# A change to a kernel

A Trainium2 kernel in Tile. Each change is traced through the code before it is run; then its result is given, and at the end why.

## The inputs

From the reference program:

~~~python
D_MODEL = 1024
BATCH = 1
SEQ = 512
DEPTH = 2
N_MIXERS = 2
EPS = 1e-6
ATTN_HEADS = 16
ATTN_KV_HEADS = 4
ATTN_HEAD_DIM = D_MODEL // ATTN_HEADS
ATTN_GROUP = ATTN_HEADS // ATTN_KV_HEADS
WINDOW = 128
BLOCK = 128
ROPE_THETA = 500000.0
ROPE_DIM = ATTN_HEAD_DIM // 4
Q_W = ATTN_HEADS * ATTN_HEAD_DIM
KV_W = ATTN_KV_HEADS * ATTN_HEAD_DIM
MEM_LEN = 256
MEM_HEADS = 4
MEM_HEAD_DIM = 128
MEM_W = MEM_HEADS * MEM_HEAD_DIM
LRU_WIDTH = D_MODEL
LRU_BLOCKS = 8
LRU_BLOCK_DIM = LRU_WIDTH // LRU_BLOCKS
LRU_C = 8.0
CONV_WIDTH = 4
CONV_LEFT = (CONV_WIDTH - 1) // 2
ATTN_IN_W = Q_W + 2 * KV_W + MEM_W
LRU_IN_W = 2 * LRU_WIDTH + MEM_W
MIX_OUT_W = Q_W + MEM_W
D_FF = 4 * D_MODEL
NEG = -1e30
kernel_name = "hybrid_window_gqa_rglru_memxattn_encoder"
_drawn_inputs = setup_inputs
def setup_inputs(seed: int = 0) -> dict:
    key = jax.random.key(seed)
    ks = jax.random.split(key, 24)
    n_attn = (DEPTH + N_MIXERS - 1) // N_MIXERS
    n_lru = DEPTH // N_MIXERS
    f32 = jnp.float32
    def nrm(k, shape, scale):
        return jax.random.normal(k, shape, f32) * scale
    u = jax.random.uniform(ks[20], (n_lru, 2, LRU_WIDTH), f32, minval=0.9, maxval=0.999)
    s = u ** (1.0 / LRU_C)
    lam = jnp.log(s) - jnp.log1p(-s)
    positions = (jnp.arange(SEQ, dtype=jnp.int32)[None, :]
                 + jax.random.randint(ks[21], (BATCH, 1), 0, 1024, dtype=jnp.int32))
    return {
        "x": nrm(ks[0], (BATCH, SEQ, D_MODEL), 1.0),
        "mem": nrm(ks[1], (BATCH, MEM_LEN, D_MODEL), 1.0),
        "positions": positions,
        "mix_norm": 1.0 + nrm(ks[2], (DEPTH, D_MODEL), 0.05),
        "mlp_norm": 1.0 + nrm(ks[3], (DEPTH, D_MODEL), 0.05),
        "mem_norm": 1.0 + nrm(ks[4], (D_MODEL,), 0.05),
        "final_norm": 1.0 + nrm(ks[5], (D_MODEL,), 0.05),
        "w_mem_kv": nrm(ks[6], (DEPTH, D_MODEL, 2 * MEM_W), D_MODEL ** -0.5),
        "w_out": nrm(ks[7], (DEPTH, MIX_OUT_W, D_MODEL), MIX_OUT_W ** -0.5),
        "w_up": nrm(ks[8], (DEPTH, D_MODEL, D_FF), D_MODEL ** -0.5),
        "w_down": nrm(ks[9], (DEPTH, D_FF, D_MODEL), D_FF ** -0.5),
        "attn_w_in": nrm(ks[10], (n_attn, D_MODEL, ATTN_IN_W), D_MODEL ** -0.5),
        "attn_sinks": nrm(ks[11], (n_attn, ATTN_HEADS), 0.5),
        "lru_w_in": nrm(ks[12], (n_lru, D_MODEL, LRU_IN_W), D_MODEL ** -0.5),
        "lru_conv_w": nrm(ks[13], (n_lru, CONV_WIDTH, LRU_WIDTH), CONV_WIDTH ** -0.5),
        "lru_conv_b": nrm(ks[14], (n_lru, LRU_WIDTH), 0.02),
        "lru_wa": nrm(ks[15], (n_lru, 2, LRU_BLOCKS, LRU_BLOCK_DIM, LRU_BLOCK_DIM), LRU_BLOCK_DIM ** -0.5),
        "lru_ba": nrm(ks[16], (n_lru, 2, LRU_WIDTH), 0.02),
        "lru_wx": nrm(ks[17], (n_lru, 2, LRU_BLOCKS, LRU_BLOCK_DIM, LRU_BLOCK_DIM), LRU_BLOCK_DIM ** -0.5),
        "lru_bx": nrm(ks[18], (n_lru, 2, LRU_WIDTH), 0.02),
        "lru_lambda": lam,
    }
def setup_inputs(seed=0):
    import zlib
    import numpy as np
    out = dict(_drawn_inputs(seed))
    spreads = {}
    factors = {'mem_norm': 8.0,
     'attn_sinks': 24.929,
     'lru_ba': 64.0,
     'lru_bx': 61.561,
     'lru_conv_b': 3.362}
    for name, (base, spread) in spreads.items():
        noise = np.random.default_rng([zlib.crc32(name.encode()), seed]).standard_normal(out[name].shape)
        drawn = base * np.exp(spread * noise) if base else spread * noise
        out[name] = __import__('jax').numpy.asarray(drawn.astype(out[name].dtype))
    for name, factor in factors.items():
        out[name] = (out[name] * factor).astype(out[name].dtype)
    return out
~~~

## The kernel

This version passes the check below. Parts that the changes do not touch are left out, as marked.

~~~python
from contextlib import ExitStack
import numpy as np
import concourse.bass as bass
import concourse.tile as tile
from concourse import mybir
from concourse._compat import with_exitstack
F32 = mybir.dt.float32
F32R = mybir.dt.float32r
I32 = mybir.dt.int32
AF = mybir.ActivationFunctionType
ALU = mybir.AluOpType
AX = mybir.AxisListType.X
PSUM = bass.MemoryType.PSUM
EPS = 1e-6
NEG = -1e30
S = 512
M = 256
D = 1024
KD = D // 128
NT = S // 128
MAGIC = 12582912.0
TWO_PI = 2.0 * np.pi
PI_BELOW = 3.141592
N_WTS = 208
C_MIX, C_MLP, C_MEM, C_FIN = 0, 16, 32, 40
C_CW, C_CB, C_BA, C_BX, C_LAM = 48, 80, 88, 104, 120
C_FREQ, C_SIGN, C_HPI, C_END = 136, 137, 138, 139
AHEAD_W = 250
AHEAD_E = 300
AHEAD_R = 60
AHEAD_T = 60
RAWS = 10
FIN_AT = 5
PRODUCTS = (1, 6, 7, 5, 3, 2, 4)
def two_pi_parts():
    parts, rest = [], TWO_PI
    for _ in range(3):
        e = np.floor(np.log2(rest)) - 6
        p = np.floor(rest / 2.0 ** e) * 2.0 ** e
        parts.append(float(p))
        rest -= p
    parts.append(float(np.float32(rest)))
    return parts
@with_exitstack
def trunk(ctx: ExitStack, tc, xT_d, memT_d, wts_d, cols_d, ident_d, mask_d, pos_d, sink_d, outT_d, out_d, order):
    nc = tc.nc
    V, A, T = nc.vector, nc.scalar, nc.tensor
    const = ctx.enter_context(tc.tile_pool(name="const", bufs=1))
    wp = ctx.enter_context(tc.tile_pool(name="wp", bufs=3))
    P = nc.gpsimd
    st = ctx.enter_context(tc.tile_pool(name="st", bufs=2))
    ps_m = ctx.enter_context(tc.tile_pool(name="ps_m", bufs=3, space=PSUM))
    ps_a = ctx.enter_context(tc.tile_pool(name="ps_a", bufs=2, space=PSUM))
    cols = const.tile([128, C_END], F32, name="cols")
    ident = const.tile([128, 128], F32, name="ident")
    ones = const.tile([128, 128], F32, name="ones")
    mask = const.tile([128, 384], F32, name="mask")
    sink = const.tile([128, 16], F32, name="sink")
    nsink = const.tile([128, 16], F32, name="nsink")
    m_bc = const.tile([128, M], F32, name="m_bc")
    m_col = const.tile([128, 2], F32, name="m_col")
    xall = const.tile([128, KD, S], F32, name="xT")
    xT = [xall[:, c] for c in range(KD)]
    def ahead(n):
        return tc.high_priority(offset=n)
    def col(i):
        return cols[:, i:i + 1]
    fetched = []
    def load_w(*key):
        if fetched:
            return split_w(*fetched.pop(0), key)
        return split_w(*fetch_w(), key)
    def fetch_w(pool=None):
        raw = (pool or wp).tile([128, 1024], F32, tag="raw", name="raw")
        nc.sync.dma_start(out=raw, in_=wts_d[fetch_n[0]])
        fetch_n[0] += 1
        return (raw,)
    fetch_n = [0]
    def split_w(raw, key):
        order.append(key)
        h = wp.tile([128, 1024], F32R, tag="wh", name="wh")
        l = wp.tile([128, 1024], F32R, tag="wl", name="wl")
        with ahead(AHEAD_W):
            A.copy(out=h, in_=raw)
            V.tensor_tensor(out=l, in0=raw, in1=h.bitcast(F32), op=ALU.subtract)
        return h, l
    def mm3(out, lhsT, rhs, start, stop):
        T.matmul(out, lhsT=lhsT[0], rhs=rhs[0], start=start, stop=False)
        T.matmul(out, lhsT=lhsT[0], rhs=rhs[1], start=False, stop=False)
        T.matmul(out, lhsT=lhsT[1], rhs=rhs[0], start=False, stop=stop)
    def part(pair, *idx):
        return (pair[(slice(None), 0) + idx], pair[(slice(None), 1) + idx])
    def wcol(w, i, n=128):
        return (w[0][:, i * n:(i + 1) * n], w[1][:, i * n:(i + 1) * n])
    def tok(t):
        return slice(t * 128, (t + 1) * 128)
    def mtile(n=S, name="mm"):
        return ps_m.tile([128, n], F32, tag="mm", name=name)
    def split(dst, src):
        A.copy(out=dst[0], in_=src)
        V.tensor_tensor(out=dst[1], in0=src, in1=dst[0].bitcast(F32), op=ALU.subtract)
    def split_scaled(dst, src, g):
        A.activation(out=dst[0], in_=src, func=AF.Copy, scale=g)
        V.scalar_tensor_tensor(out=dst[1], in0=src, scalar=g, in1=dst[0].bitcast(F32),
                               op0=ALU.mult, op1=ALU.subtract)
    def add_square(acc, src, first):
        if first:
            A.activation(out=acc, in_=src, func=AF.Square)
        else:
            sq = st.tile([128, S], F32, tag="sq", name="sq")[:, :src.shape[-1]]
            A.activation(out=sq, in_=src, func=AF.Square)
            V.tensor_tensor(out=acc, in0=acc, in1=sq, op=ALU.add)
    def rstd_of(acc, n, bc, pool=None):
        with ahead(AHEAD_R):
            r = rstd_cols([acc], n)
            nt = n // 128
            dg = (pool or st).tile([128, 4, 128], F32, tag="dg" if pool else "sq", name="dg")
            for t in range(nt):
                V.tensor_scalar(out=dg[:, t, :], in0=ident, scalar1=r[:, t:t + 1], scalar2=None, op0=ALU.mult)
            pb = ps_a.tile([128, S], F32, tag="pv", name="ps_bc", bufs=1)
            T.matmul(pb[:, :n], lhsT=ones, rhs=dg[:, :nt, :].rearrange("p t c -> p (t c)"), start=True, stop=True)
            A.copy(out=bc, in_=pb[:, :n])
        return r
    def rstd_cols(accs, n):
        nt = n // 128
        ps = ps_a.tile([128, S], F32, tag="pv", name="ps_ss", bufs=1)
        for t in range(nt):
            for i, acc in enumerate(accs):
                T.matmul(ps[:, t:t + 1], lhsT=acc[:, tok(t)], rhs=ones[:, 0:1], start=i == 0, stop=i == len(accs) - 1)
        v = st.tile([128, 4], F32, tag="v", name="v")[:, :nt]
        q = st.tile([128, 4], F32, tag="q", name="q")[:, :nt]
        r = st.tile([128, 4], F32, tag="r", name="r")[:, :nt]
        V.tensor_scalar(out=v, in0=ps[:, :nt], scalar1=1.0 / D, scalar2=EPS, op0=ALU.mult, op1=ALU.add)
        A.activation(out=q, in_=v, func=AF.Sqrt)
        V.reciprocal(out=r, in_=q)
        V.scalar_tensor_tensor(out=q, in0=r, scalar=-0.5, in1=r, op0=ALU.mult, op1=ALU.mult)
        V.tensor_tensor(out=q, in0=q, in1=v, op=ALU.mult)
        V.scalar_tensor_tensor(out=r, in0=q, scalar=1.5, in1=r, op0=ALU.add, op1=ALU.mult)
        return r
    def norm_in(pool, gcol):
        h = []
        acc = st.tile([128, S], F32, tag="acc", name="acc", bufs=1)
        for c in range(KD):
            t = pool.tile([128, 2, S], F32R, tag="h", name="h", bufs=KD)
            split_scaled(part(t), xT[c], col(gcol + c))
            add_square(acc, xT[c], c == 0)
            h.append(t)
        bc = st.tile([128, S], F32, tag="bc", name="bc", bufs=1)
        return h, rstd_of(acc, S, bc), bc
    def norm_full(pool, gcol):
        acc = st.tile([128, S], F32, tag="acc", name="acc", bufs=1)
        for c in range(KD):
            add_square(acc, xT[c], c == 0)
        bc = st.tile([128, S], F32, tag="bc", name="bc", bufs=1)
        rstd_of(acc, S, bc)
        h = []
        for c in range(KD):
            x = st.tile([128, S], F32, tag="sq", name="xn")
            V.scalar_tensor_tensor(out=x, in0=xT[c], scalar=col(gcol + c), in1=bc, op0=ALU.mult, op1=ALU.mult)
            t = pool.tile([128, 2, S], F32R, tag="h", name="h", bufs=KD)
            split(part(t), x)
            h.append(t)
        return h
    def proj(w, h, name):
        ps = mtile(S, name)
        for k in range(KD):
            mm3(ps, wcol(w, k), part(h[k]), k == 0, k == KD - 1)
        return ps
    def add_x(c, ps, cut=slice(0, S)):
        with ahead(AHEAD_E):
            V.tensor_tensor(out=xT[c][:, cut], in0=xT[c][:, cut], in1=ps, op=ALU.add)
    def w_out_group(l, row, o):
        for n2 in range(4):
            w = load_w("o", f"w_out{l}", row, n2 * 256)
            for n in range(2):
                ps = mtile(S, "ps_o")
                for k in range(4):
                    mm3(ps, wcol(w, n * 4 + k), part(o[k]), k == 0, k == 3)
                add_x(n2 * 2 + n, ps)
    def load_mem(pool, bufs=KD):
        raws, hs = [], []
        for c in range(KD):
            raw = pool.tile([128, M], F32, tag="mraw", name="mraw", bufs=bufs)
            nc.sync.dma_start(out=raw, in_=memT_d[c])
            raws.append(raw)
        for c in range(KD):
            t = pool.tile([128, 2, M], F32R, tag="memH", name="memH", bufs=KD)
            split_scaled(part(t), raws[c], col(C_MEM + c))
            hs.append(t)
        return raws, hs
    def mkv_tiles(pool):
        return ([pool.tile([128, 2, M], F32R, tag="mkh", name="mkh", bufs=4) for _ in range(4)],
                [pool.tile([128, 2, S], F32R, tag="mvh", name="mvh", bufs=2) for _ in range(2)])
    def mem_kv(l, pool, memH, mkh, mvh, stats=None, after_load=lambda: None):
        for i in range(4):
            w = load_w("s", f"w_mem{l}", i * 128)
            after_load()
            ps = ps_a.tile([128, M], F32, tag=("sc", "pt")[i % 2], name="ps_mk")
            for k in range(KD):
                mm3(ps, wcol(w, k), part(memH[k]), k == 0, k == KD - 1)
            if i == 0 and stats:
                stats()
            t = pool.tile([128, M], F32, tag="mkf", name="mkf", bufs=2)
            with ahead(AHEAD_E):
                V.tensor_tensor(out=t, in0=ps, in1=m_bc, op=ALU.mult)
            split(part(mkh[i]), t)
        for i in range(2):
            ps = [mtile(256, "ps_mv") for _ in range(2)]
            for half in range(2):
                w = load_w("m", f"w_mem{l}", half * 512, 512 + i * 256)
                after_load()
                for t in range(2):
                    for k in range(4):
                        mm3(ps[t], part(memH[half * 4 + k], tok(t)), wcol(w, k, 256), half == 0 and k == 0,
                            half == 1 and k == 3)
            for t in range(2):
                with ahead(AHEAD_E):
                    split_scaled(part(mvh[t], slice(i * 256, (i + 1) * 256)), ps[t], m_col[:, t:t + 1])
    def mem_attn(pool, w_in, col0, mkh, mvh, h, bc, o, bufs=2):
        for hd in range(4):
            ps = proj(load_w("s", w_in, col0 + hd * 128), h, "ps_mq")
            q = pool.tile([128, 2, S], F32R, tag="mq", name="mq", bufs=2)
            if bc is None:
                split_scaled(part(q), ps, 128.0 ** -0.5)
            else:
                qf = pool.tile([128, S], F32, tag="mqf", name="mqf", bufs=2)
                V.scalar_tensor_tensor(out=qf, in0=ps, scalar=128.0 ** -0.5, in1=bc, op0=ALU.mult, op1=ALU.mult)
                split(part(q), qf)
            p = pool.tile([128, NT, M], F32, tag="mp", name="mp", bufs=2)
            nm = pool.tile([128, NT], F32, tag="mnm", name="mnm", bufs=2)
            sm = pool.tile([128, NT], F32, tag="msm", name="msm", bufs=2)
            for g in range(2):
                sc = ps_a.tile([128, 2, M], F32, tag="sc", name="sc")
                for t2 in range(2):
                    mm3(sc[:, t2, :], part(q, tok(g * 2 + t2)), part(mkh[hd]), True, True)
                V.tensor_reduce(out=nm[:, g * 2:g * 2 + 2], in_=sc, axis=AX, op=ALU.max, negate=True)
                for t2 in range(2):
                    t = g * 2 + t2
                    A.activation(out=p[:, t, :], in_=sc[:, t2, :], func=AF.Exp, bias=nm[:, t:t + 1], scale=1.0,
                                 accum_out=sm[:, t:t + 1])
            V.reciprocal(out=sm, in_=sm)
            for t in range(NT):
                A.activation(out=p[:, t, :], in_=p[:, t, :], func=AF.Copy, scale=sm[:, t:t + 1])
            op = ps_a.tile([128, S], F32, tag="pv", name="pv", bufs=1)
            for m in range(2):
                pt = ps_a.tile([128, S], F32, tag="pt", name="pt")
                for t in range(NT):
                    T.transpose(pt[:, tok(t)], p[:, t, tok(m)], ident)
                ptr = pool.tile([128, 2, S], F32R, tag="mpt", name="mpt", bufs=2)
                split(part(ptr), pt)
                mm3(op, part(mvh[m], tok(hd)), part(ptr), m == 0, m == 1)
            split(part(o[hd]), op)
    class Quad:
        def __init__(self, pool, mat, k0, n0, first=False):
            self.a, self.pool, self.first = {}, pool, first
            self.key = ("q", mat, k0, n0)
        def raw(self, i, j):
            if (i, j) not in self.a:
                t = fetch_w(None if self.first or (i, j) == (0, 1) else self.pool)[0]
                order.append(self.key + (i, j))
                self.a[i, j] = t
            return self.a[i, j]
        def operand(self, i):
            a = self.raw
            if i == 1:
                a(0, 0), a(1, 0), a(1, 1)
                op = split_raw(a(0, 0))
                with ahead(AHEAD_W):
                    P.tensor_tensor(out=a(0, 0), in0=a(0, 0), in1=a(1, 0), op=ALU.add)
                    self.n = self.pool.tile([128, 1024], F32, tag="raw", name="wsum")
                    P.tensor_tensor(out=self.n, in0=a(0, 0), in1=a(1, 1), op=ALU.add)
            elif i == 6:
                op = split_raw(self.n)
                a(0, 1)
                with ahead(AHEAD_W):
                    P.tensor_tensor(out=a(1, 0), in0=a(1, 0), in1=a(1, 1), op=ALU.add)
            elif i == 7:
                op = split_raw(a(0, 0))
            elif i == 5:
                op = split_raw(a(1, 0))
                with ahead(AHEAD_W):
                    P.tensor_tensor(out=self.n, in0=self.n, in1=a(0, 1), op=ALU.add)
            else:
                op = split_raw({3: self.n, 2: a(0, 1), 4: a(1, 1)}[i])
            return op
    def split_raw(raw):
        h = wp.tile([128, 1024], F32R, tag="wh", name="wh")
        l = wp.tile([128, 1024], F32R, tag="wl", name="wl")
        with ahead(AHEAD_W):
            A.copy(out=h, in_=raw)
            V.tensor_tensor(out=l, in0=raw, in1=h.bitcast(F32), op=ALU.subtract)
        return h, l
    def blocks_of(pool):
        return {n: pool.tile([128, 4, 256], F32, tag=f"b{n}", name=f"b{n}", bufs=1) for n in (11, 12, 21, 22, 0)}
    def activations(pool, tag, b, bufs):
        def factor(i, fine=False):
            t = pool.tile([128, 2, 4, 256], F32R, tag=tag, name=tag, bufs=bufs)
            src = b[{1: 11, 6: 0, 7: 12, 5: 11, 3: 22, 2: 21, 4: 0}[i]]
            with ahead(AHEAD_T):
                if i == 4:
                    V.tensor_tensor(out=b[0], in0=b[0], in1=b[21], op=ALU.subtract)
                for k in (((0, 2), (2, 4)) if i == 1 else ((0, 4),)):
                    k = slice(*k)
                    h, l, x = t[:, 0, k], t[:, 1, k], src[:, k]
                    if i == 6:
                        A.activation(out=h, in_=x, func=AF.Copy, scale=-1.0)
                        V.scalar_tensor_tensor(out=l, in0=x, scalar=-1.0, in1=h.bitcast(F32), op0=ALU.mult,
                                               op1=ALU.subtract)
                    else:
                        split((h, l), x)
                if i == 1:
                    V.tensor_tensor(out=b[11], in0=b[11], in1=b[12], op=ALU.subtract)
                    V.tensor_tensor(out=b[0], in0=b[22], in1=b[11], op=ALU.add)
                    V.tensor_tensor(out=b[12], in0=b[22], in1=b[12], op=ALU.subtract)
            return t
        return factor
    def seven(quads, factor, taken):
        x, y, z = {}, {}, {}
        for i in PRODUCTS:
            t = factor(i)
            for q, w in enumerate(quads):
                wh, wl = w.operand(i)
                if i in (1, 2, 7):
                    {1: x, 2: y, 7: z}[i][q] = seven_bank()
                bank = (x if i in (1, 6, 5, 3) else y if i == 2 else z)[q]
                for p in range(2):
                    out = bank[:, p * 256:(p + 1) * 256]
                    for k in range(4):
                        c = slice((p * 4 + k) * 128, (p * 4 + k + 1) * 128)
                        first, last = i in (1, 2, 7) and p == 0 and k == 0, p == 1 and k == 3
                        T.matmul(out, lhsT=wh[:, c], rhs=t[:, 0, k], start=first, stop=False,
                                 skip_group_check=True)
                        T.matmul(out, lhsT=wh[:, c], rhs=t[:, 1, k], start=False, stop=False,
                                 skip_group_check=True)
                        T.matmul(out, lhsT=wl[:, c], rhs=t[:, 0, k], start=False, stop=last,
                                 skip_group_check=True)
                with ahead(AHEAD_E):
                    taken(q, i, bank.rearrange("p (a t) -> p a t", a=2))
    n_bank = [0]
    def seven_bank():
        n_bank[0] += 1
        if n_bank[0] % 5 < 3:
            return mtile(S, "ps_7")
        return ps_a.tile([128, S], F32, tag=("sc", "pt")[n_bank[0] % 2], name="ps_7")
    HALVES = (slice(0, 256), slice(256, 512))
    def mlp(l, extra=None):
        hpm = tc.tile_pool(name=f"hm{l}", bufs=7, side="right")
        hm = hpm.__enter__()
        with tc.tile_pool(name=f"raws{l}", bufs=RAWS) as rp, tc.tile_pool(name=f"mlp{l}", bufs=2) as up:
            b = blocks_of(up)
            acc = st.tile([128, S], F32, tag="acc", name="acc", bufs=1)
            for c in range(KD):
                for t in range(2):
                    A.activation(out=b[(11, 12, 21, 22)[c % 2 * 2 + t]][:, c // 2], in_=xT[c][:, HALVES[t]],
                                 func=AF.Copy, scale=col(C_MLP + 8 * l + c))
                add_square(acc, xT[c], c == 0)
            bc = st.tile([128, S], F32, tag="bc", name="bc", bufs=1)
            make = activations(hm, "h7", b, 7)
            h = {}
            def h_of(i):
                if i not in h:
                    h[i] = make(i)
                    if i == 1:
                        rstd_of(acc, S, bc)
                return h[i]
            def emit_up(g):
                if g == 0:
                    for i in PRODUCTS:
                        h_of(i)
                b.update(blocks_of(up))
                def taken(q, i, bank):
                    k = slice(q * 2, q * 2 + 2)
                    if i in (1, 6):
                        A.copy(out=b[{1: 11, 6: 21}[i]][:, k], in_=bank)
                    elif i == 5:
                        A.copy(out=b[22][:, k], in_=bank)
                        finish(22, k, zs[q], True)
                    elif i == 7:
                        zs[q] = bank
                    else:
                        finish({3: 12, 2: 11, 4: 21}[i], k, bank, i != 3)
                def finish(n, k, bank, more):
                    u = b[n][:, k]
                    if more:
                        V.tensor_tensor(out=u, in0=bank, in1=u, op=ALU.add)
                        bank = u
                    half = bc[:, HALVES[n % 10 - 1]].rearrange("p (o t) -> p o t", o=1).to_broadcast([128, 2, 256])
                    V.scalar_tensor_tensor(out=u, in0=bank, scalar=0.0, in1=half,
                                           op0=ALU.max if n < 20 else ALU.min, op1=ALU.mult)
                    A.activation(out=u, in_=u, func=AF.Square)
                zs = {}
                seven([Quad(rp, f"w_up{l}", 0, g * 8 + q * 4, g + q == 0) for q in range(2)], h_of, taken)
            def emit_down(g):
                def taken(q, i, bank):
                    if i == 7:
                        zs[q] = bank
                    for n in {1: (11,), 6: (21,), 7: (), 5: (22, 220), 3: (12,), 2: (11,), 4: (21,)}[i]:
                        src = bank
                        if n == 220:
                            n, src = 22, zs[q]
                        i0 = q * 4 + n // 10 - 1
                        dst = xall[:, i0:i0 + 3:2, HALVES[n % 10 - 1]]
                        V.tensor_tensor(out=dst, in0=dst, in1=src, op=ALU.add if n < 20 else ALU.subtract)
                zs = {}
                seven([Quad(rp, f"w_down{l}", g * 1024, q * 4) for q in range(2)],
                      activations(up, "u7", b, 2), taken)
            def emit_last():
                with tc.tile_pool(name="last", bufs=4, side="right") as lp:
                    u = {}
                    for n in (11, 21, 12, 22):
                        u[n] = lp.tile([128, 2, 4, 256], F32R, tag="ul", name="ul")
                        for k in range(2):
                            k = slice(2 * k, 2 * k + 2)
                            split((u[n][:, 0, k], u[n][:, 1, k]), b[n][:, k])
                    def down(w, half):
                        ps = mtile(256, "ps_d")
                        for k in range(KD):
                            mm3(ps, wcol(w, k), part(u[(11, 21)[k % 2] + half], k // 2), k == 0, k == KD - 1)
                        return ps
                    acc = st.tile([128, S], F32, tag="acc", name="acc", bufs=1)
                    for c in range(5):
                        w = load_w("s", f"w_down{l}", c * 128, 3 * 1024)
                        for half in range(2):
                            add_x(c, down(w, half), HALVES[half])
                        add_square(acc, xT[c], c == 0)
                    w = [load_w("s", f"w_down{l}", c * 128, 3 * 1024) for c in (5, 6, 7)]
                    for half in range(2):
                        cut = HALVES[half]
                        for c in (5, 6, 7):
                            add_x(c, down(w[c - 5], half), cut)
                            if half == 0 or c < 7:
                                add_square(acc[:, cut], xT[c][:, cut], False)
                        if half == 0:
                            final_first(acc, lp)
                    final_rest(acc, lp)
            for g in range(4):
                emit_up(g)
# ... lines 438 to 441 left out
                if g == 3 and l == 1:
                    emit_last()
                else:
                    emit_down(g)
    def final_first(acc, pool):
        cut = slice(0, 256)
        bc = pool.tile([128, 256], F32, tag="bcf", name="bcf")
        rstd_of(acc[:, cut], 256, bc, pool)
        for c in range(KD):
            V.scalar_tensor_tensor(out=xT[c][:, cut], in0=xT[c][:, cut], scalar=col(C_FIN + c), in1=bc,
                                   op0=ALU.mult, op1=ALU.mult)
            nc.sync.dma_start(out=outT_d[c], in_=xT[c][:, cut])
    def final_rest(acc, pool):
        cut = slice(256, S)
        sq = pool.tile([128, 256], F32, tag="bcf", name="sq7")
        A.activation(out=sq, in_=xT[7][:, cut], func=AF.Square)
        turned = [ps_a.tile([128, S], F32, tag=t, name="ps_out") for t in ("sc", "pt", "sc", "pt")]
        r = None
        for c in range(KD):
            A.activation(out=xT[c][:, cut], in_=xT[c][:, cut], func=AF.Copy, scale=col(C_FIN + c))
            if c == FIN_AT:
                r = rstd_cols([acc[:, cut], sq], 256)
            for t in range(2):
                T.transpose(turned[t * 2 + c // 4][:, tok(c % 4)], xT[c][:, tok(2 + t)], ident)
        for i in range(4):
            t, d = i // 2, i % 2
            o = pool.tile([128, S], F32, tag="fo", name="fo", bufs=4)
            if d == 0:
                A.activation(out=o, in_=turned[i], func=AF.Copy, scale=r[:, t:t + 1])
            else:
                V.tensor_scalar(out=o, in0=turned[i], scalar1=r[:, t:t + 1], scalar2=None, op0=ALU.mult)
            (nc.scalar if d == 0 else nc.sync).dma_start(out=out_d[tok(t), d * S:(d + 1) * S], in_=o)
    nc.gpsimd.memset(ones, 1.0)
    warm = const.tile([128, 1], F32, name="warm")
    A.activation(out=warm, in_=ones[:, 0:1], func=AF.Sqrt)
    nc.sync.dma_start(out=cols, in_=cols_d)
    nc.scalar.dma_start(out=ident, in_=ident_d)
    h_pool = tc.tile_pool(name="hp0", bufs=KD)
    hp = h_pool.__enter__()
    rope_pool = tc.tile_pool(name="ropet", bufs=2)
    rpt = rope_pool.__enter__()
    mkv_pool = tc.tile_pool(name="mkv0", bufs=1)
    kv0 = mkv_pool.__enter__()
    at_a = tc.tile_pool(name="at_a", bufs=1, side="right")
    ap = at_a.__enter__()
    mkh, mvh = mkv_tiles(kv0)
    with tc.tile_pool(name="memp", bufs=1) as mp:
        fetched.append(fetch_w())
        raws, memH = load_mem(mp)
        fetched.extend([fetch_w(), fetch_w()])
        x_left = list(range(KD))
        def load_x():
            if x_left:
                c = x_left.pop(0)
                nc.sync.dma_start(out=xT[c], in_=xT_d[c])
        def mem_stats():
            macc = mp.tile([128, M], F32, tag="macc", name="macc")
            for c in range(KD):
                add_square(macc, raws[c], c == 0)
            V.tensor_copy(out=m_col, in_=rstd_of(macc, M, m_bc))
        mem_kv(0, mp, memH, mkh, mvh, mem_stats, load_x)
    h, rcol, bc = norm_in(hp, C_MIX)
    om = ap.tile([128, 4, 2, S], F32R, tag="om", name="om")
    o_mem = [om[:, j] for j in range(4)]
    ma_pool = tc.tile_pool(name="ma0", bufs=2)
    mem_attn(ma_pool.__enter__(), "attn_in", 1536, mkh, mvh, h, bc, o_mem)
    nc.scalar.dma_start(out=mask, in_=mask_d)
    nc.scalar.dma_start(out=sink, in_=sink_d.partition_broadcast(128))
    V.tensor_scalar(out=nsink, in0=sink, scalar1=-1.0, scalar2=None, op0=ALU.mult)
    ck = rpt.tile([128, S], F32, name="ck", bufs=1)
    sk = rpt.tile([128, S], F32, name="sk", bufs=1)
    with tc.tile_pool(name="rope", bufs=1) as rp:
        posi = rp.tile([128, S], I32, name="posi")
        nc.sync.dma_start(out=posi, in_=pos_d.partition_broadcast(128))
        ang = rp.tile([128, S], F32, name="ang")
        kk = rp.tile([128, S], F32, name="kk")
        V.tensor_copy(out=ang, in_=posi)
        V.tensor_scalar(out=ang, in0=ang, scalar1=col(C_FREQ), scalar2=None, op0=ALU.mult)
        for unit in (4096.0, 1.0):
            V.tensor_scalar(out=kk, in0=ang, scalar1=1.0 / (TWO_PI * unit), scalar2=MAGIC, op0=ALU.mult, op1=ALU.add)
            V.tensor_scalar(out=kk, in0=kk, scalar1=-MAGIC, scalar2=None, op0=ALU.add)
            for p in two_pi_parts():
                V.scalar_tensor_tensor(out=ang, in0=kk, scalar=-p * unit, in1=ang, op0=ALU.mult, op1=ALU.add)
        V.tensor_scalar(out=ang, in0=ang, scalar1=PI_BELOW, scalar2=-PI_BELOW, op0=ALU.min, op1=ALU.max)
        A.activation(out=sk, in_=ang, func=AF.Sin)
        A.activation(out=ck, in_=ang, func=AF.Abs)
        A.activation(out=ck, in_=ck, func=AF.Sin, scale=-1.0, bias=col(C_HPI))
    V.scalar_tensor_tensor(out=sk, in0=sk, scalar=col(C_SIGN), in1=bc, op0=ALU.mult, op1=ALU.mult)
    V.tensor_tensor(out=ck, in0=ck, in1=bc, op=ALU.mult)
    HALF = (slice(0, 64), slice(64, 128))
    swap = [i ^ 8 for i in range(32)]
    ka, vv, qq = {}, {}, {}
    for g in range(2):
        for ab in range(2):
            ka[g, ab] = ap.tile([128, 2, S], F32R, tag="k", name="k", bufs=4)
    for t in range(NT):
        vv[t] = ap.tile([128, 2, 2, 192], F32R, tag="v", name="v", bufs=NT)
        nc.gpsimd.memset(vv[t][:, :, :, 64:128].bitcast(F32), 0.0)
    def rope(ps):
        t = rpt.tile([128, S], F32, tag="rt", name="rt")
        sh = rpt.tile([128, S], F32, tag="rs", name="rs")
        with ahead(AHEAD_E):
            V.tensor_tensor(out=t, in0=ps, in1=ck, op=ALU.mult)
            V.stream_shuffle(out=sh, in_=ps, mask=swap)
        V.tensor_tensor(out=sh, in0=sh, in1=sk, op=ALU.mult)
        V.tensor_tensor(out=t, in0=t, in1=sh, op=ALU.add)
        return t
    for g in range(2):
        t = rope(proj(load_w("s", "attn_in", 1024 + g * 128), h, "ps_k"))
        for ab in range(2):
            k, s = ka[g, ab], HALF[ab]
            for to in HALF:
                A.copy(out=k[to, 0], in_=t[s])
            for to in HALF:
                V.tensor_tensor(out=k[to, 1], in0=t[s], in1=k[s, 0].bitcast(F32), op=ALU.subtract)
    wv = [load_w("m", "attn_in", half * 512, 1280) for half in range(2)]
    for t in range(NT):
        ps = mtile(256, "ps_v")
        for k in range(KD):
            mm3(ps, part(h[k], tok(t)), wcol(wv[k // 4], k % 4, 256), k == 0, k == KD - 1)
        src = ps.rearrange("p (g a e) -> p g a e", g=2, a=2)
        for g in range(2):
            dst = [vv[t][:, i, g, :].rearrange("p (a e) -> p a e", a=3)[:, 0:3:2, :] for i in range(2)]
            with ahead(AHEAD_E):
                split_scaled(dst, src[:, g], rcol[:, t:t + 1])
    ma_pool.__exit__(None, None, None)
    mkv_pool.__exit__(None, None, None)
    at_b = tc.tile_pool(name="at_b", bufs=1, side="right")
    qp = at_b.__enter__()
    for g in range(2):
        for j in range(4):
            t = rope(proj(load_w("s", "attn_in", (g * 4 + j) * 128), h, "ps_q"))
            qq[g, j] = qp.tile([128, 2, S], F32R, tag="q", name="q", bufs=8)
            for ab in range(2):
                s, q = HALF[ab], qq[g, j][:, ab]
                A.copy(out=q[s], in_=t[s])
                V.tensor_tensor(out=q[HALF[1 - ab]], in0=t[s], in1=q[s].bitcast(F32), op=ALU.subtract)
    rope_pool.__exit__(None, None, None)
    h_pool.__exit__(None, None, None)
    def win_attn(g, pool, o):
        for n in range(NT):
            k0, k1 = max(0, n - 1), min(NT, n + 2)
            nk = (k1 - k0) * 128
            m0 = (k0 - n + 1) * 128
            op = ps_a.tile([128, S], F32, tag="pv", name="pv", bufs=1)
            for ab in range(2):
                p = pool.tile([128, 4, 384], F32, tag="p", name="p", bufs=3)
                nm = pool.tile([128, 4], F32, tag="nm", name="nm", bufs=3)
                sm = pool.tile([128, 4], F32, tag="sm", name="sm", bufs=3)
                dn = pool.tile([128, 4], F32, tag="dn", name="dn", bufs=3)
                c0 = g * 8 + ab * 4
                for j in range(4):
                    sc = ps_a.tile([128, S], F32, tag="sc", name="sc")[:, :nk]
# ... lines 595 to 597 left out
                    V.tensor_tensor_reduce(out=p[:, j, :nk], in0=sc, in1=mask[:, m0:m0 + nk],
                                           scale=-0.125, scalar=nsink[:, c0 + j:c0 + j + 1], op0=ALU.add, op1=ALU.min,
                                           accum_out=nm[:, j:j + 1])
                    A.activation(out=p[:, j, :nk], in_=p[:, j, :nk], func=AF.Exp, bias=nm[:, j:j + 1], scale=-1.0,
                                 accum_out=sm[:, j:j + 1])
                V.tensor_tensor(out=dn, in0=sink[:, c0:c0 + 4], in1=nm, op=ALU.add)
# ... lines 604 to 612 left out
                for kb in range(k0, k1):
                    pt = ps_a.tile([128, S], F32, tag="pt", name="pt")
                    for j in range(4):
                        T.transpose(pt[:, tok(j)], p[:, j, tok(kb - k0)], ident)
                    ptr = pool.tile([128, 2, S], F32R, tag="ptr", name="ptr", bufs=3)
# ... lines 618 to 622 left out
    at_c = tc.tile_pool(name="at_c", bufs=1, side="right")
    cp = at_c.__enter__()
    with tc.tile_pool(name="wa", bufs=2) as wa:
        o = [None, None]
        o[0] = cp.tile([128, 4, 2, S], F32R, name="o0")
        win_attn(0, wa, o[0])
        o[1] = cp.tile([128, 4, 2, S], F32R, name="o1")
# ... lines 630 to 636 left out
    mkv_pool = tc.tile_pool(name="mkv1", bufs=1, side="right")
    mem_pool = tc.tile_pool(name="memp1", bufs=1, side="right")
    mem1 = []
    def memory1():
        kv1 = mkv_pool.__enter__()
        mp = mem_pool.__enter__()
        mem1.extend([mkv_tiles(kv1), mp, load_mem(mp, 4)[1]])
    mlp(0, memory1)
    (mkh, mvh), mp, memH = mem1
    h_pool = tc.tile_pool(name="hp1", bufs=KD)
    hp = h_pool.__enter__()
    lo = tc.tile_pool(name="lo", bufs=KD)
# ... lines 649 to 652 left out
    o_mem = [lop.tile([128, 2, S], F32R, tag="o", name="om") for _ in range(4)]
    with tc.tile_pool(name="mem1", bufs=1) as m1:
        mem_attn(m1, "lru_in", 2048, mkh, mvh, h, None, o_mem)
    mkv_pool.__exit__(None, None, None)
    lr = tc.tile_pool(name="lr", bufs=2)
    lp = lr.__enter__()
    lam = cols[:, C_LAM:C_LAM + 16]
    sp4, sp8, ta, tb, te = [lp.tile([128, 16], F32, name=n, bufs=1) for n in ("sp4", "sp8", "ta", "tb", "te")]
    V.tensor_scalar(out=ta, in0=lam, scalar1=-1.0, scalar2=None, op0=ALU.mult)
    V.tensor_tensor(out=tb, in0=lam, in1=ta, op=ALU.min)
    A.activation(out=te, in_=tb, func=AF.Exp)
    V.tensor_scalar(out=tb, in0=te, scalar1=2.0, scalar2=None, op0=ALU.add)
    V.reciprocal(out=tb, in_=tb)
    V.tensor_tensor(out=te, in0=te, in1=tb, op=ALU.mult)
    V.tensor_tensor(out=tb, in0=te, in1=te, op=ALU.mult)
    V.memset(sp4, 1.0 / 19)
    for i in range(8, -1, -1):
        V.tensor_tensor(out=sp4, in0=sp4, in1=tb, op=ALU.mult)
        V.tensor_scalar(out=sp4, in0=sp4, scalar1=1.0 / (2 * i + 1), scalar2=None, op0=ALU.add)
    V.tensor_tensor(out=sp4, in0=sp4, in1=te, op=ALU.mult)
    V.tensor_scalar(out=sp4, in0=sp4, scalar1=2.0, scalar2=None, op0=ALU.mult)
    V.tensor_scalar(out=ta, in0=ta, scalar1=0.0, scalar2=None, op0=ALU.max)
    V.tensor_tensor(out=ta, in0=ta, in1=sp4, op=ALU.add)
    V.tensor_scalar(out=sp4, in0=ta, scalar1=4.0, scalar2=None, op0=ALU.mult)
    V.tensor_scalar(out=sp8, in0=ta, scalar1=-8.0, scalar2=None, op0=ALU.mult)
    rt, it, tt, xcs, xhs, hs, o_l = {}, {}, {}, {}, {}, {}, {}
    def xb_pair(c2):
        for c in (c2, c2 + 1):
            ps = proj(load_w("s", "lru_in", c * 128), h, "ps_xb")
            xc = xcs[c] = lp.tile([128, S], F32, tag="xc", name="xc", bufs=4)
# ... lines 683 to 689 left out
            xhs[c] = lp.tile([128, 2, S], F32R, tag="xh", name="xh", bufs=4)
            split(part(xhs[c]), xc)
    def lru_pair(c2):
        cs = (c2, c2 + 1)
        wg = load_w("g", c2)
        for e, c in enumerate(cs):
            rt[c] = lp.tile([128, 2, S], F32, tag="rt", name="rt", bufs=3)
            it[c] = lp.tile([128, 2, S], F32, tag="it", name="it", bufs=3)
            tt[c] = lp.tile([128, 2, S], F32, tag="tt", name="tt", bufs=3)
            for d in range(2):
                for b, (dst, bias) in enumerate(((rt[c], C_BA), (it[c], C_BX))):
                    pg = ps_a.tile([128, S], F32, tag=("sc", "pt")[b], name="ps_g")
# ... lines 702 to 713 left out
        for c in cs:
# ... lines 715 to 724 left out
            hs[c] = lp.tile([128, S], F32, tag="hs", name="hs", bufs=4)
            V.tensor_tensor(out=hs[c], in0=rt[c][:, 0, :], in1=rt[c][:, 1, :], op=ALU.add)
    def gate_pair(c2):
        for c in (c2, c2 + 1):
            ps = proj(load_w("s", "lru_in", 1024 + c * 128), h, "ps_gt")
            gl = lp.tile([128, S], F32, tag="gl", name="gl")
            A.activation(out=gl, in_=ps, func=AF.Gelu_apprx_tanh)
            V.tensor_tensor(out=gl, in0=gl, in1=hs[c], op=ALU.mult)
            o_l[c] = lop.tile([128, 2, S], F32R, tag="o", name="ol")
            split(part(o_l[c]), gl)
# ... lines 735 to 744 left out
    mlp(1)
def pack_weights(order, mats, lru_wa, lru_wx):
    out = np.empty((len(order), 128, 1024), np.float32)
    for i, key in enumerate(order):
# ... lines 749 to 766 left out
def pack_cols(mix_norm, mlp_norm, mem_norm, final_norm, conv_w, conv_b, ba, bx, lam):
    freq, sign, half_pi = np.zeros((3, 128), np.float32)
    inv = (500000.0 ** (-2.0 * np.arange(8) / 16)).astype(np.float32)
    half_pi[:] = np.pi / 2
    for p in range(128):
        if p % 64 < 16:
            freq[p] = inv[p % 8]
            sign[p] = -1.0 if p % 64 < 8 else 1.0
    rows = [a.reshape(-1, 128) for a in (mix_norm, mlp_norm, mem_norm, final_norm, conv_w, conv_b, ba, bx, lam)]
    return np.ascontiguousarray(np.concatenate(rows + [freq[None], sign[None], half_pi[None]], 0).T)
def kernel(x, mem, positions, mix_norm, mlp_norm, mem_norm, final_norm, w_mem_kv, w_out, w_up, w_down, attn_w_in,
# ... lines 778 to 804 left out
    args = [nc.dram_tensor(n, a.shape, mybir.dt.from_np(a.dtype), kind="ExternalInput").ap() for n, a in arrays.items()]
    outs = [nc.dram_tensor(n, sh, F32, kind="ExternalOutput").ap()
            for n, sh in (("outT", (8, 128, 256)), ("out", (256, 1024)))]
    order = []
# ... lines 809 to 813 left out
    first, rest = r.results[0]["outT"], r.results[0]["out"]
    return np.concatenate([first.reshape(1024, 256).T, rest], 0)[None]
~~~

## The check

Each version is built for the chip and then run in the instruction-level simulator with its race detector on. The run must end, and the outputs must be finite and agree with the reference within bounds. A version can fail by a data race, a semaphore race, a deadlock, NaN or inf, wrong values, a read of memory that it has not written, or a refusal by the build. The simulator fills memory that was never written with NaN and refuses most reads of bytes that still belong to an earlier tile. Tile gives a tile its slot at its first write; tiles of one tag take their slots in the order in which the code first writes them, while other ready work may be reordered; a deadlock over slots is found when the kernel is built.

## Change 1, to the kernel above

~~~diff
--- before.py
+++ after.py
@@ -21,7 +21,7 @@
 MAGIC = 12582912.0
 TWO_PI = 2.0 * np.pi
 PI_BELOW = 3.141592
-N_WTS = 208
+N_WTS = 298
 C_MIX, C_MLP, C_MEM, C_FIN = 0, 16, 32, 40
 C_CW, C_CB, C_BA, C_BX, C_LAM = 48, 80, 88, 104, 120
 C_FREQ, C_SIGN, C_HPI, C_END = 136, 137, 138, 139
@@ -29,7 +29,7 @@
 AHEAD_E = 300
 AHEAD_R = 60
 AHEAD_T = 60
-RAWS = 10
+RAWS = 9
 FIN_AT = 5
 PRODUCTS = (1, 6, 7, 5, 3, 2, 4)
 def two_pi_parts():
@@ -46,7 +46,7 @@
     nc = tc.nc
     V, A, T = nc.vector, nc.scalar, nc.tensor
     const = ctx.enter_context(tc.tile_pool(name="const", bufs=1))
-    wp = ctx.enter_context(tc.tile_pool(name="wp", bufs=3))
+    wp = ctx.enter_context(tc.tile_pool(name="wp", bufs=4))
     P = nc.gpsimd
     st = ctx.enter_context(tc.tile_pool(name="st", bufs=2))
     ps_m = ctx.enter_context(tc.tile_pool(name="ps_m", bufs=3, space=PSUM))
@@ -71,7 +71,7 @@
             return split_w(*fetched.pop(0), key)
         return split_w(*fetch_w(), key)
     def fetch_w(pool=None):
-        raw = (pool or wp).tile([128, 1024], F32, tag="raw", name="raw")
+        raw = (pool or wp).tile([128, 1024], F32, tag="raw", name="raw", bufs=RAWS if pool else 2)
         nc.sync.dma_start(out=raw, in_=wts_d[fetch_n[0]])
         fetch_n[0] += 1
         return (raw,)
@@ -254,44 +254,40 @@
         def __init__(self, pool, mat, k0, n0, first=False):
             self.a, self.pool, self.first = {}, pool, first
             self.key = ("q", mat, k0, n0)
-        def raw(self, i, j):
-            if (i, j) not in self.a:
-                t = fetch_w(None if self.first or (i, j) == (0, 1) else self.pool)[0]
-                order.append(self.key + (i, j))
-                self.a[i, j] = t
-            return self.a[i, j]
+        def load(self, *parts):
+            t = fetch_w(None if self.first or parts == ((0, 1),) else self.pool)[0]
+            order.append(self.key + parts[0])
+            if len(parts) > 1:
+                P.dma_start(out=t, in_=wts_d[fetch_n[0]], accum_op=ALU.add)
+                fetch_n[0] += 1
+                order.append(self.key + parts[1])
+            return t
         def operand(self, i):
-            a = self.raw
-            if i == 1:
-                a(0, 0), a(1, 0), a(1, 1)
-                op = split_raw(a(0, 0))
-                with ahead(AHEAD_W):
-                    P.tensor_tensor(out=a(0, 0), in0=a(0, 0), in1=a(1, 0), op=ALU.add)
-                    self.n = self.pool.tile([128, 1024], F32, tag="raw", name="wsum")
-                    P.tensor_tensor(out=self.n, in0=a(0, 0), in1=a(1, 1), op=ALU.add)
-            elif i == 6:
-                op = split_raw(self.n)
-                a(0, 1)
-                with ahead(AHEAD_W):
-                    P.tensor_tensor(out=a(1, 0), in0=a(1, 0), in1=a(1, 1), op=ALU.add)
-            elif i == 7:
-                op = split_raw(a(0, 0))
-            elif i == 5:
-                op = split_raw(a(1, 0))
-                with ahead(AHEAD_W):
-                    P.tensor_tensor(out=self.n, in0=self.n, in1=a(0, 1), op=ALU.add)
-            else:
-                op = split_raw({3: self.n, 2: a(0, 1), 4: a(1, 1)}[i])
+            a = self.a
+            with ahead(AHEAD_W):
+                if i == 1:
+                    a[11], a["s3"] = self.load((0, 0)), self.load((0, 0), (1, 0))
+                    a[22] = self.load((1, 1))
+                    a["n"] = self.pool.tile([128, 1024], F32, tag="raw", name="wsum")
+                    V.tensor_tensor(out=a["n"], in0=a["s3"], in1=a[22], op=ALU.add)
+                elif i == 6:
+                    a["s1"], a[12] = self.load((1, 0), (1, 1)), self.load((0, 1))
+                op = split_raw(a[{1: 11, 6: "n", 7: "s3", 5: "s1", 3: "n", 2: 12, 4: 22}[i]])
+                if i == 6:
+                    V.tensor_tensor(out=a["n"], in0=a["n"], in1=a[12], op=ALU.add)
             return op
     def split_raw(raw):
         h = wp.tile([128, 1024], F32R, tag="wh", name="wh")
         l = wp.tile([128, 1024], F32R, tag="wl", name="wl")
-        with ahead(AHEAD_W):
-            A.copy(out=h, in_=raw)
-            V.tensor_tensor(out=l, in0=raw, in1=h.bitcast(F32), op=ALU.subtract)
+        A.copy(out=h, in_=raw)
+        V.tensor_tensor(out=l, in0=raw, in1=h.bitcast(F32), op=ALU.subtract)
         return h, l
     def blocks_of(pool):
-        return {n: pool.tile([128, 4, 256], F32, tag=f"b{n}", name=f"b{n}", bufs=1) for n in (11, 12, 21, 22, 0)}
+        b = {0: pool.tile([128, 4, 256], F32, tag="b0", name="b0", bufs=1)}
+        for j in (1, 2):
+            b[j] = pool.tile([128, 2, 4, 256], F32, tag=f"b{j}", name=f"b{j}", bufs=1)
+            b[j * 10 + 1], b[j * 10 + 2] = b[j][:, 0], b[j][:, 1]
+        return b
     def activations(pool, tag, b, bufs):
         def factor(i, fine=False):
             t = pool.tile([128, 2, 4, 256], F32R, tag=tag, name=tag, bufs=bufs)
@@ -350,18 +346,18 @@
             b = blocks_of(up)
             acc = st.tile([128, S], F32, tag="acc", name="acc", bufs=1)
             for c in range(KD):
-                for t in range(2):
-                    A.activation(out=b[(11, 12, 21, 22)[c % 2 * 2 + t]][:, c // 2], in_=xT[c][:, HALVES[t]],
-                                 func=AF.Copy, scale=col(C_MLP + 8 * l + c))
                 add_square(acc, xT[c], c == 0)
             bc = st.tile([128, S], F32, tag="bc", name="bc", bufs=1)
+            rstd_of(acc, S, bc)
+            for c in range(KD):
+                two = [a.rearrange("p (t s) -> p t s", t=2) for a in (xT[c], bc)]
+                V.scalar_tensor_tensor(out=b[c % 2 + 1][:, :, c // 2], in0=two[0], scalar=col(C_MLP + 8 * l + c),
+                                       in1=two[1], op0=ALU.mult, op1=ALU.mult)
             make = activations(hm, "h7", b, 7)
             h = {}
             def h_of(i):
                 if i not in h:
                     h[i] = make(i)
-                    if i == 1:
-                        rstd_of(acc, S, bc)
                 return h[i]
             def emit_up(g):
                 if g == 0:
@@ -384,9 +380,7 @@
                     if more:
                         V.tensor_tensor(out=u, in0=bank, in1=u, op=ALU.add)
                         bank = u
-                    half = bc[:, HALVES[n % 10 - 1]].rearrange("p (o t) -> p o t", o=1).to_broadcast([128, 2, 256])
-                    V.scalar_tensor_tensor(out=u, in0=bank, scalar=0.0, in1=half,
-                                           op0=ALU.max if n < 20 else ALU.min, op1=ALU.mult)
+                    A.activation(out=u, in_=bank, func=AF.Relu, scale=1.0 if n < 20 else -1.0)
                     A.activation(out=u, in_=u, func=AF.Square)
                 zs = {}
                 seven([Quad(rp, f"w_up{l}", 0, g * 8 + q * 4, g + q == 0) for q in range(2)], h_of, taken)
@@ -488,7 +482,7 @@
     with tc.tile_pool(name="memp", bufs=1) as mp:
         fetched.append(fetch_w())
         raws, memH = load_mem(mp)
-        fetched.extend([fetch_w(), fetch_w()])
+        fetched.append(fetch_w())
         x_left = list(range(KD))
         def load_x():
             if x_left:
~~~

### Trace

1. The hunks in the diff's order.
- `N_WTS` 208 to 298: rows of the packed weights.
- `RAWS` 10 to 9: slots of tag `raw` in pool `raws{l}`.
- `wp` bufs 3 to 4: slots of `wh` and `wl`.
- `fetch_w` passes `bufs=RAWS if pool else 2`: `raw` in `wp` goes from 3 slots to 2.
- `Quad`: sums of two weight blocks come from an accumulating DMA on the Pool queue; `n` is added on Vector.
- `split_raw` loses its `ahead`; `blocks_of` makes `b[1]`, `b[2]` with views 11, 12, 21, 22.
- `mlp`: normalisation moves ahead of the up product, `finish` becomes a Relu with scale ±1.
- The start prefetches two weights, not three.

2. Does 298 match? Quads: up 4×2 in both layers, down 4×2 in layer 0 and 3×2 in layer 1, so 8+8+8+6 = 30. A quad used to fetch 4 rows. Now it fetches (0,0); (0,0)+(1,0); (1,1); (1,0)+(1,1); (0,1), which is 7. 30×3 = 90, and 208+90 = 298. In `load`, each `fetch_n` increment has its `order.append` beside it, so row and key stay aligned. The keys keep the old form; the body of `pack_weights` is partly left out.

3. Is the accumulating DMA ordered and legal? `P.dma_start(out=t, in_=..., accum_op=ALU.add)` is issued from GpSimd, and the Trainium skill's DMA page gives accumulation to SWDGE only. It also warns that an accumulate beside another access to the same bytes loses data unless the earlier DMA's semaphore is waited on. Here `t` is written by the sync DMA in `fetch_w` and then by this one; both are plain tile accesses that Tile tracks as write after write, with its own semaphores. No element is named twice. Both operands are F32, so there is no cast. Closed.

4. Are the weight sums the same? Old `n` was (0,0)+(1,0)+(1,1); the new one is `s3` + `a[22]`, the same. Factor 7 used (0,0)+(1,0), now `s3`. Factor 5 used (1,0)+(1,1), now `s1`. Factor 3 used `n`+(0,1); the new add follows the split of `n` at i = 6. Factors 1, 2 and 4 map to 11, 12 and 22. Closed.

5. Is the normalisation right? Channel c went to blocks `(11, 12, 21, 22)[c % 2 * 2 + t]`; now `b[c % 2 + 1][:, :, c // 2]` has shape [128, 2, 256], with t on the middle axis, matching `two[0]` and `two[1]`. c = 0 writes 11 and 12 at k 0; c = 7 writes 21 and 22 at k 3. `bc` is written by `rstd_of` above this loop. The norm factor is per token, so it commutes with the up product. The signs: for n ≥ 20 the old code squared min(u, 0), the new one squares Relu(−u), which is equal. `u` in `bank` may lie in PSUM, which ScalarE reads.

6. Space: `wh` and `wl` each gain one 4 KiB slot and `raw` in `wp` loses one, +4 KiB per partition; in `mlp` `RAWS` gives 4 KiB back. The total outside cannot be formed from the printed parts.

7. Now the slots of `raw` in `wp`: there are 2. Who uses them in `mlp`? `load` takes `None if self.first or parts == ((0, 1),) else self.pool`. `first` is true for `g + q == 0`. So for that quad (q0) all five loads go to `wp`, and q1's (0,1) load goes there too. In code order: 11, s3, 22 at i = 1; then s1, 12 at i = 6, all of q0; then 12 of q1 at i = 6.

8. By hand. 11 takes slot A and s3 slot B. 22 needs a slot: A frees after `split_raw(a[11])`, which depends only on the load of 11, and other ready work may move ahead of the waiting add. 22 takes A. Then `n` = s3 + 22, in `rp`. At i = 6 the split of `n` proceeds. s1 needs a slot: s3 is last read by the split at i = 7, and 22 by the split at i = 4. Can the i = 7 split run first? `wh` before it is i1q0, i1q1, i6q0, i6q1; q1's `n`, s3 and 22 lie in `rp`, so these need nothing from s1. `wh` has 4 slots, and i7q0 takes the first after the matmuls of product 1. So B frees and s1 takes it.

9. 12 of q0 needs a slot next. s1 frees at the split at i = 5, whose `wh` comes after i7q0 and i7q1, both ready. So 12 of q0 takes B. Live now: A holds 22 of q0, B holds 12 of q0.

10. Which frees for 12 of q1? 22 of q0 is last read by the split at i = 4. 12 of q0 is last read by the split at i = 2. `PRODUCTS` is (1, 6, 7, 5, 3, 2, 4), and `seven` runs both quads per factor. So `wh` order is i3q0, i3q1, i2q0, i2q1, i4q0. The split i3q1 reads q1's `n` after `V.tensor_tensor(out=a["n"], in0=a["n"], in1=a[12], op=ALU.add)`, which reads 12 of q1. So 12 of q1 waits for i2q0 or i4q0; each writes a `wh` tile after i3q1's in the tag's order; i3q1 waits for 12 of q1. That closes a cycle.

11. Could i2q0 pass i3q1? Its `wh` and `wl` are tiles of the same tags, and these are first written in code order, so no reordering helps; the four slots do not change the order. Does the earlier version resolve the count? With 3 slots, q0 held (0,0), (1,0), (1,1); its (0,1) took the slot of (0,0) after i = 7, and q1's (0,1) that of (1,0) after i = 5. Three tiles, 22, 12 of q0 and 12 of q1, have to be live together, and the new code has two slots.

12. Remaining: later pairs of the same `mlp` call put only the two (0,1) tiles in `wp`, which fits two slots. At the start two prefetched raws fit two slots: `fetched` pops before any further fetch.

13. Weighing: arithmetic, row count and the accumulating DMA hold. The slot cycle in the first up group of `mlp(0)` exists on every schedule and is met when the kernel is built, before anything is simulated. The forecast is a deadlock over the `raw` slots of `wp`.

Verdict before the run: it deadlocks (chance of passing: 7 in 100).

### Result

The version deadlocked.

~~~text
DeadlockException: Deadlock detected!
Tile raw_3112 (needed by I-3113, InstDMACopy from kernel.py::75) is waiting for a slot of tag 'raw' (without tag= or offset=, a tile's tag is its name) of pool 'wp' (bufs=2); all of that tag's slots are held by raw_3001, raw_3077.
Tile wsum_3506 (needed by I-3507, InstTensorTensor from kernel.py::272) is waiting for a slot of tag 'raw' of pool 'raws0' (bufs=9); all of that tag's slots are held by raw_3040, raw_3460, raw_3462, raw_3465, raw_3499, raw_3501, raw_3504, wsum_3042, wsum_3467.
If the tiles on a line above must be live at the same time, raise bufs= for their tag or give some of them another tag.
  line 803, in kernel: with tile.TileContext(nc) as tc:
~~~

## Trying a fix

Steps 8 to 11 found it: raw_3112 is 12 of q1, and raw_3001 and raw_3077 are 22 and 12 of q0. wsum_3506 in raws0 waits behind that stalled pair. Sending q0's 22 to raws0 leaves two long-lived tiles in wp and adds no slot.

~~~diff
--- before.py
+++ after.py
@@ -256,5 +256,5 @@
             self.key = ("q", mat, k0, n0)
         def load(self, *parts):
-            t = fetch_w(None if self.first or parts == ((0, 1),) else self.pool)[0]
+            t = fetch_w(self.pool if parts == ((1, 1),) or not self.first and parts != ((0, 1),) else None)[0]
             order.append(self.key + parts[0])
             if len(parts) > 1:
~~~

In wp, s1 takes the slot of 11, 12 of q0 that of s3 after factor 7, and 12 of q1 that of s1 after factor 5; none waits for factor 3 or later. The first pair now puts seven tiles in raws{l}, within nine slots, and both layers are mended. Space stays as it was. The remaining risk is a fault behind the deadlock: the SBUF total, the accumulating DMA, or the left-out packing lines. Chance of passing: 83 in 100.

The patched version passed the check.

The run confirms that no deadlock over slots is left in either layer's first up group (waits for a slot remain, but each one ends) and that no second fault lay behind the deadlock in the check; the patched version was not run on a chip. The patch cures the fault for the check. It gives up one early load: the first quad's (1,1) block now needs `raws{l}` instead of a slot of `wp`. The other hunks passed only together with it.

## Why change 1 failed

The rule is the stated one: tiles of one tag are first written in the order in which the code writes them, so a tile waiting for a slot needs a holder whose last reader does not itself have to wait for the waiting tile's consumer. Here the order of `wh` and `wl` fixes that sequence of readers. Before the change, `wp` had three `raw` slots, and the sums written in place let (0,0) and (1,0) free theirs by products 7 and 5.

On a chip. The build stops while the instructions are being ordered, so no program exists and nothing reaches a chip.

The trace in hindsight. The forecast was right. Step 10 decided it: the second quad's (0,1) tile needs a slot before either holder is released; step 9 named the two holders. Recounted: 30 quads, 7 rows each against 4, so 208 + 90 = 298; `wp` grows 4 KiB net; `{1: 11, 6: "n", 7: "s3", 5: "s1", 3: "n", 2: 12, 4: 22}` matches the old factors. Step 2 leaned in part on the left-out `pack_weights`. The patched version differs only in the pool choice, so its pass also settles the doubts on row count, accumulating DMA, signs, space and normalisation in the check.

To carry over. When a change cuts a tag's `bufs` or moves which tiles use it, list for each tile its last reader, and check whether every holder's last reader has to wait for the waiting tile's consumer, through data or through the first-write order of another tag.
